# A change to a kernel

A Trainium2 kernel in raw Bass. Each change is traced through the code before it is run; then its result is given, and at the end why.

## The inputs

From the reference program:

~~~python
D_MODEL = 1024
BATCH = 1
SEQ = 512
DEPTH = 1
DEC_BATCH = 8
DEC_SEQ = 4
PAST_LEN = 2048
PAGE_SIZE = 128
HEAD_DIM = 64
D_ATT = D_MODEL
N_ATT_HEADS = D_ATT // HEAD_DIM
D_SSM = D_MODEL
N_SSM_HEADS = D_SSM // HEAD_DIM
N_SSM_GROUPS = 2
D_STATE = 128
CONV_WIDTH = 4
CONV_DIM = D_SSM + 2 * N_SSM_GROUPS * D_STATE
SSD_CHUNK = 128
D_MIX = D_ATT + D_SSM
DILATED_CONFIGS = ((128, 1), (512, 4), (2048, 16))
MAX_WINDOW = 2048
ATT_BLOCK = 128
PEER_HEADS = 8
PEER_NKEYS = 128
PEER_EXPERTS = PEER_NKEYS * PEER_NKEYS
PEER_TOPK = 16
PEER_DKEY = 256
PEER_BLOCK = 128
LN_EPS = 1e-5
RMS_EPS = 1e-5
ALPHA = (2 * DEPTH) ** 0.25
BETA = (8 * DEPTH) ** -0.25
Q_OFF = 0
K_OFF = D_ATT
V_OFF = 2 * D_ATT
Z_OFF = 3 * D_ATT
XBC_OFF = Z_OFF + D_SSM
DT_OFF = XBC_OFF + CONV_DIM
N_IN = DT_OFF + N_SSM_HEADS
kernel_name = 'hybrid_ssd_dilated_peer_step'
~~~

The reference program's inputs, by name, type and shape:

~~~text
x_prompt: float32 [1, 512, 1024]
x_sample: float32 [8, 4, 1024]
cache_k: float32 [1, 8, 2048, 16, 64]
cache_v: float32 [1, 8, 2048, 16, 64]
state_conv: float32 [1, 8, 3, 1536]
state_ssm: float32 [1, 8, 16, 64, 128]
w_in: float32 [1, 1024, 5648]
conv_w: float32 [1, 1536, 4]
conv_b: float32 [1, 1536]
dt_bias: float32 [1, 16]
a_log: float32 [1, 16]
d_skip: float32 [1, 16]
ssm_norm_g: float32 [1, 1024]
w_out: float32 [1, 2048, 1024]
ln1_g: float32 [1, 1024]
ln1_b: float32 [1, 1024]
peer_wq: float32 [1, 1024, 2048]
peer_keys: float32 [1, 2, 128, 128]
peer_u: float32 [1, 16384, 1024]
peer_v: float32 [1, 16384, 1024]
ln2_g: float32 [1, 1024]
ln2_b: float32 [1, 1024]
~~~

## The kernel

This version passes the check below. Parts that the changes do not touch are left out, as marked.

~~~python
import math
from contextlib import ExitStack
import numpy as np
import concourse.bass as bass
from concourse import mybir
F32 = mybir.dt.float32
U32 = mybir.dt.uint32
F32R = mybir.dt.float32r
I32 = mybir.dt.int32
ALU = mybir.AluOpType
ACT = mybir.ActivationFunctionType
AX = mybir.AxisListType
P = 128
D = 1024
DC = D // P
SEQ, NB, NT = 512, 8, 4
NS = NB * NT
TOK = SEQ + NS
HALF = TOK // 2
QT = SEQ // P
TILES = QT + 1
H, E = 16, 64
GR, N = 2, 128
CW = 4
XF = 12
PAST, WIN = 2048, 2048
BLOCK = 128
DILATIONS = ((128, 1), (512, 4), (2048, 16))
KOLD = 96
KEYS = 512 + KOLD * NT
KB = KEYS // P
KALL = KEYS + NT
# ... lines 33 to 41 left out
FOLD = P // NS
RING = 8
SLOTS_S = SLOTS // FOLD
def rows(i):
    return P if i < QT else NS
def sees(dist):
    n = np.zeros(dist.shape, np.int64)
    for window, dil in DILATIONS:
        n += (dist >= 0) & (dist <= window) & (dist % dil == 0)
    return n
def penalty(dist, head):
    slope = 2.0 ** (-8.0 * (head + 1) / H)
    n = sees(dist)
    return np.where(n > 0, -slope * dist + np.log(np.maximum(n, 1)), NEG).astype(np.float32)
# ... lines 56 to 67 stand in the diff
    tri_s = (tri * same).astype(np.float32)
    seq_of = ((l // NT) == np.arange(NB)[None, :]) & (l < NS)
    cols = {
        "fold": np.tile(np.eye(NS, dtype=np.float32), (FOLD, 1)),
        "ident": np.eye(P, dtype=np.float32),
        "ones": np.ones((P, P), np.float32),
        "tri": tri, "ntri": -tri, "hide": np.where(l <= i, 0.0, NEG).astype(np.float32),
        "tri_s": tri_s, "ntri_s": -tri_s, "same_s": same.astype(np.float32),
        "hide_s": np.where((l <= i) & same, 0.0, NEG).astype(np.float32),
        "iota": np.broadcast_to(np.arange(P, dtype=np.float32), (P, P)),
        "seqrow": seq_of.astype(np.float32),
        "seqcol": np.broadcast_to((np.arange(NS)[None, :] // NT == np.arange(NB)[:, None]).reshape(1, -1), (P, NB * NS)),
    }
    at, parts = {}, []
    n = 0
    for name, a in cols.items():
        at[name] = (n, a.shape[1])
        parts.append(a)
        n += a.shape[1]
    return at, np.ascontiguousarray(np.concatenate(parts, 1).astype(np.float32)), prompt_bias, np.ascontiguousarray(sample_bias)
# ... lines 88 to 104 left out
def layer(nc, t):
    ctx = ExitStack()
    with ctx:
# ... lines 108 to 111 left out
        def overlay(at, *dims, kind=F32):
            n = len(overlays)
            with nc.sbuf_tensor(f"under{n}", [P, int(at * KW)], F32):
                with nc.sbuf_tensor(f"overlay{n}", [P, int(np.prod(dims))], kind) as tensor:
# ... lines 116 to 125 left out
        def cut(at, *dims):
            n = int(np.prod(dims))
            assert at * KW + n <= 206 * KW, (at, dims)
            return shaped(arena[:, int(at * KW):int(at * KW) + n], dims)
# ... lines 130 to 137 left out
        ident, ones = const("ident"), const("ones")
        small = lambda at, *dims: cut(6.25 + at / KW, *dims)
        qk = cut(10, 16, TOK)
        vz = cut(44, TILES, 2 * D)
        mixT = cut(84, 16, TOK)
        att = cut(101, QT, D)
        xbc = cut(124, XF, 3 + TOK)
        xc = xbc[:, :, 3:]
        ext = cut(149.75, XF, NB * 7)
        ctail = cut(152.5, XF, 3)
        TPAD = TILES * P
        xraw = overlay(44, DC, TOK)
        dtw_raw, oldconv = overlay(62, DC, H), cut(64, XF, NB * 3)
        dtw = overlay(62.5, DC, H, kind=F32R), overlay(63, DC, H, kind=F32R)
        ratio, ratio_r = cut(66, TILES, H), cut(66.5, TILES, H)
        xs = overlay(84, DC, TPAD, kind=F32R), overlay(104, DC, TPAD, kind=F32R)
        nothing = overlay(67, TPAD - TOK)
        wraw, ws = overlay(153, 4, DC, P), (overlay(169, 4, DC, P, kind=F32R), overlay(185, 4, DC, P, kind=F32R))
# ... lines 156 to 169 stand in the diff
        dt, dA = small(108, TILES, H), small(188, TILES, H)
        tmpa, tmpb = small(268, TILES, H), small(348, TILES, H)
        nmax, den, rden = small(428, 4), small(432, 4), small(436, 4)
        negA = small(440, H)
        eacs, wend, etot = small(456, H), small(472, H), small(488, H)
        wsum = small(504, H)
        stat = small(520, 8)
        dAm, decs = small(528, NB * H), small(656, NB * H)
        bank = ctx.enter_context(nc.psum_tensor("bank", [P, 8, 512], F32))
        consts_in, dtw_in = sem("consts_in"), sem("dtw_in")
        x_in = [sem(f"x_in{s}") for s in range(2)]
        x_hi, x_lo, x_pad = sem("x_hi"), sem("x_lo"), sem("x_pad")
# ... lines 182 to 188 left out
        dve_chain = Steps(sem("dve_chain"))
        act_chain = Steps(sem("act_chain"))
        silu_done = sem("silu_done")
        staged, bias_in = sem("staged"), [sem(f"bias_in{s}") for s in range(2)]
        scores_ready, max_ready = sem("scores_ready"), sem("max_ready")
        attT_ready, attT_kept = sem("attT_ready"), sem("attT_kept")
        stores = [0]
        def store(eng, dst, src):
            eng.dma_start(dst, src).then_inc(stored, 16)
# ... lines 198 to 200 left out
        CHUNK = (WIN - NT) * D // 16
        PIECE = CHUNK // 16
        def copy_cache(sp, side, x):
            src, dst = (("cache_k", "o_ks"), ("cache_vall", "o_vsall"))[side]
            cutout = lambda ap, lo: ap.rearrange("b s d -> b (s d)")[:, bass.ds(x * CHUNK + lo, CHUNK)]\
                .rearrange("b (s n) -> s b n", n=PIECE)
            sp.dma_start(cutout(t[dst], 0), cutout(t[src], NT * D)).then_inc(copied, 16)
# ... lines 208 to 210 left out
        def sp_project(sp):
# ... lines 212 to 216 left out
            with sp.Fori(0, BLOCKS // 4) as x:
                for s in range(4):
                    sp.wait_ge(w_lo, x * 4 + (s + 1))
                    sp.dma_start(wraw[:, s], t["w_in"][bass.ds(x * 4 + s, 1)].rearrange("s p c f -> p (s c) f"))\
                        .then_inc(w_raw[s], 16)
                copy_cache(sp, 0, x)
        def act_consts(act):
            act.dma_start(consts, t["consts"]).then_inc(consts_in, 16)
            for dst, name in ((convw, "conv_w"), (convb, "conv_b"), (dtb, "dt_bias"), (alog, "a_log"), (dskip, "d_skip")):
                act.dma_start(dst, t[name]).then_inc(consts_in, 16)
        def act_project(act):
            for c in range(DC):
                act.wait_ge(x_in[c // 4], 16)
                act.copy(xs[0][:, c, 0:TOK], xraw[:, c]).then_inc(x_hi, 1)
            act.wait_ge(dtw_in, 32)
            act.copy(dtw[0], dtw_raw).then_inc(x_hi, 1)
            def hi(x, s, free):
                act.wait_ge(w_raw[s], x * 16 + 16)
                act.wait_ge(*free)
                act.copy(ws[0][:, s], wraw[:, s]).then_inc(w_hi, 1)
# ... lines 237 to 248 left out
        def pool_project(pool):
            pool.sem_inc(w_lo, 4)
# ... lines 251 to 266 left out
        def pe_project(pe):
            pe.sem_inc(feat_ready, 4)
# ... lines 269 to 276 left out
            with pe.Fori(0, FT // 4) as x:
                for s in range(4):
# ... lines 279 to 281 left out
                    for half in range(2):
                        for c in range(DC):
                            mm = product(pe, bank[:, 2 * (s % 2) + half, 0:HALF], [w[:, s, c] for w in ws],
                                         [v[:, c, half * HALF:(half + 1) * HALF] for v in xs], c == 0, c == DC - 1)
# ... lines 286 to 296 left out
        def dve_project(dve):
            def keep(j, s, dst):
                dve.wait_ge(feat_ready, j + 5)
                dve.tensor_copy(dst.rearrange("p o (h n) -> p (o h) n", h=2),
                                bank[:, 2 * (s % 2):2 * (s % 2) + 2, 0:HALF]).then_inc(feat_kept, 1)
            with dve.Fori(0, XF // 4) as x:
                for s in range(4):
                    keep(x * 4 + s, s, xbc[:, bass.ds(x * 4 + s, 1), 3:3 + TOK])
            dve_ext(dve)
            dve_dt(dve)
            after["conv0"] = dve_chain.base + dve_chain.n
            with dve.Fori(0, 4) as x:
                dve_chain.enter(x, 3 * 2 * CW)
                for s in range(4):
                    keep(x * 4 + (XF + s), s, qk[:, bass.ds(x * 4 + s, 1)])
# ... lines 312 to 314 left out
            with dve.Fori(0, VG // 2) as x:
                for n in range(2 * TILES):
                    s, i = n // TILES, n % TILES
                    dve.wait_ge(rows_ready, x * 10 + (n + 1))
                    dve.tensor_copy(vz[0:rows(i), i, bass.ds(x * 512 + s * 256, 256)], bank[0:rows(i), 4 + n % 2, 0:2 * P]).then_inc(rows_kept, 1)
        after = {}
# ... lines 321 to 346 left out
        def act_dt(act):
            act.wait_ge(dve_chain.sem, after["abs"])
            act.activation(tmpa, tmpa, ACT.Exp, scale=-1.0).then_inc(dt_made, 1)
            act.activation(negA, alog, ACT.Exp).then_inc(dt_made, 1)
            act.wait_ge(dve_chain.sem, after["ratio"])
            act.activation(tmpb, tmpb, ACT.Ln).then_inc(dt_made, 1)
        def dve_ext(dve):
            extv = ext.rearrange("p f (b w) -> p f b w", w=7)
            dve.wait_ge(feat_kept, XF + 2)
# ... lines 356 to 359 left out
            dve_chain.wait(dve)
        def convolve(dve, f, n):
            step = dve_chain
            extv = ext.rearrange("p f (b w) -> p f b w", w=7)
            dve.wait_ge(silu_done, f + 1)
# ... lines 365 to 379 left out
        def silu(act, f):
            act.wait_ge(dve_chain.sem, f * (2 * CW) + (after["conv0"] + 2 * CW))
            n = silu_slot[0] % 3 % 2
            silu_slot[0] += 1
            act.activation(xc[:, bass.ds(f, 1)].rearrange("p o n -> p (o n)"), ctmp[:, n], ACT.Silu).then_inc(silu_done, 1)
        silu_slot = [0]
        def sp_states(sp):
            sp.wait_ge(feat_kept, FT + 2)
            store(sp, t["o_kT"], qk[:, 8:16])
            sp.wait_ge(dve_chain.sem, after["ext"])
# ... lines 390 to 392 left out
            store(sp, t["o_v"].rearrange("(i p) n -> p i n", p=P), vz[:, 0:QT, 0:D])
            sp.dma_start(t["o_vs"], vz[0:NS, QT, 0:D]).then_inc(vs_stored, 16)
# ... lines 395 to 400 left out
        def sp_bias(sp):
# ... lines 402 to 404 left out
            with sp.Fori(1, H // 2) as k:
                for s in range(2):
                    sp.wait_ge(s_free, k * 8 + (4 * s - 4 + 2))
                    sp.dma_start(bst[:, s], t["prompt_bias"][bass.ds(k * 2 + s, 1)].rearrange("h p n -> p (h n)"))\
                        .then_inc(bias_in[s], 16)
                copy_cache(sp, 1, k - 1)
        def pool_stage(pool):
            pool.wait_ge(rows_ready, VG * TILES)
            def pair(p, s):
                for dst, lo in ((qst, 0), (kst, 8)):
                    pool.tensor_copy(dst[:, s], qk[:, bass.ds(p + lo, 1), 0:SEQ].rearrange("p o n -> p (o n)")).then_inc(staged, 1)
# ... lines 416 to 422 left out
        def pe_attend(pe):
            pe.sem_inc(turned, 2)
            pe.sem_inc(pv_done, 2)
            pe.wait_ge(feat_kept, FT + 2)
            pe.wait_ge(rows_kept, VG * TILES + 2)
            pe.wait_ge(dve_chain.sem, after["dA"])
            def scores(n, s, r, i, u):
                if i == 0 and r == 0:
                    pe.wait_ge(staged, pp * 4 + (2 * s + 2))
                pe.wait_ge(s_free, u + 1)
                k = (i + 1) * P
                pe.matmul(bank[:, n % 2, 0:k], qst[E * r:E * r + E, s, i * P:(i + 1) * P], kst[E * r:E * r + E, s, 0:k],
                          start=True, stop=True).then_inc(scores_ready, 1)
            def turn(n, s, r, i, u):
                pe.wait_ge(exp_done, u + 3)
                pe.wait_ge(pt_kept, u + 1)
                for kt in range(i + 1):
                    mm = pe.transpose(bank[:, 2 + n % 2, kt * P:(kt + 1) * P], pst[:, n % 2, kt * P:(kt + 1) * P], ident)
                mm.then_inc(turned, 1)
            def values(n, s, r, i, u):
                pe.wait_ge(pt_kept, u + 3)
                pe.wait_ge(att_kept, u + 1)
                for kt in range(i + 1):
                    mm = pe.matmul(bank[:, 4 + n % 2, 0:E], ptst[:, n % 2, kt * P:(kt + 1) * P],
                                   vz[:, kt, bass.ds(pp * (4 * E) + (2 * s + r) * E, E)], start=(kt == 0), stop=(kt == i))
                mm.then_inc(pv_done, 1)
            with pe.Fori(0, H // 4) as pp:
                us = list(units(pp))
                for n in range(16 + 2):
                    if n < 16:
                        scores(*us[n])
                    if 1 <= n <= 16:
                        turn(*us[n - 1])
# ... lines 456 to 458 left out
            for n in range(2 * QT):
                i, c0 = n // 2, 4 * (n % 2)
                if n >= 2:
                    pe.wait_ge(attT_kept, n - 1)
                for c in range(4):
                    mm = pe.transpose(bank[:, 6 + n % 2, c * P:(c + 1) * P], att[:, i, (c0 + c) * P:(c0 + c + 1) * P], ident)
                mm.then_inc(attT_ready, 1)
        def dve_attend(dve):
            dve.sem_inc(s_free, 2)
            dve.sem_inc(att_kept, 2)
            def bias(n, s, r, i, u):
# ... lines 470 to 474 left out
                dve.scalar_tensor_tensor(sst[:, n % 2, 0:k], bank[:, n % 2, 0:k], E ** -0.5, bst[:, r, SEQ - k:SEQ],
                                         ALU.mult, ALU.add).then_inc(s_free, 1)
                dve.wait_ge(s_free, u + 3)
                dve.tensor_reduce(nmax[:, n % 4:n % 4 + 1], sst[:, n % 2, 0:k], AX.X, ALU.max, negate=True).then_inc(max_ready, 1)
            def norm(n, s, r, i, u):
                dve.wait_ge(exp_done, u + 3)
                dve_chain(dve.reciprocal(rden[:, n % 4:n % 4 + 1], den[:, n % 4:n % 4 + 1]))
                dve_chain.wait(dve)
                dve.wait_ge(pv_done, u + 3)
                dve.tensor_scalar(att[:, i, bass.ds(pp * (4 * E) + (2 * s + r) * E, E)], bank[:, 4 + n % 2, 0:E],
                                  rden[:, n % 4:n % 4 + 1], None, ALU.mult).then_inc(att_kept, 1)
            with dve.Fori(0, H // 4) as pp:
                dve_chain.enter(pp, 16)
                us = list(units(pp))
                for n in range(16 + 2):
                    if n < 16:
                        bias(*us[n])
                    if n >= 2:
                        norm(*us[n - 2])
            dve_chain.leave(H // 4)
        def act_attend(act):
            act.sem_inc(exp_done, 2)
            act.sem_inc(pt_kept, 2)
            def exp(n, s, r, i, u):
# ... lines 499 to 501 left out
                act.activation(pst[:, n % 2, 0:k], sst[:, n % 2, 0:k], ACT.Exp, bias=nmax[:, n % 4:n % 4 + 1],
                               accum_out=den[:, n % 4:n % 4 + 1]).then_inc(exp_done, 1)
            def keep(n, s, r, i, u):
# ... lines 505 to 507 left out
                act.copy(ptst[:, n % 2, 0:k], bank[:, 2 + n % 2, 0:k]).then_inc(pt_kept, 1)
            with act.Fori(0, H // 4) as pp:
                us = list(units(pp))
                for n in range(16 + 1):
                    if n < 16:
                        exp(*us[n])
                    if n >= 1:
                        keep(*us[n - 1])
            for n in range(2 * QT):
                i, c0 = n // 2, 4 * (n % 2)
                act.wait_ge(attT_ready, n + 1)
                act.copy(mixT[:, c0:c0 + 4, i * P:(i + 1) * P], bank[:, 6 + n % 2, :].rearrange("p (c n) -> p c n", c=4)).then_inc(attT_kept, 1)
        k_in = [sem(f"k_in{s}") for s in range(2)]
        v_in = [sem(f"v_in{s}") for s in range(3)]
        vnew_in, qd_ready, k_used, v_used = (sem(n) for n in ("vnew_in", "qd_ready", "k_used", "v_used"))
# ... lines 523 to 547 stand in the diff
                store(sp, t["o_ks"][b, WIN - NT:], ksam[b * NT:(b + 1) * NT])
                store(sp, t["o_vsall"][b, WIN - NT:], vz[b * NT:(b + 1) * NT, QT, 0:D])
            with sp.Fori(1, NB) as b:
                keys_of(b, False)
        def pool_qdiag0(pool):
# ... lines 553 to 558 stand in the diff
            dve.sem_inc(d_biased, 1)
# ... lines 560 to 593 stand in the diff
                    place_q(s, b + 2)
                keep(b - 1)
                rows_out(b)
            place_q(0, 0)
            place_q(1, 1)
            soft(0)
            place_q(0, 2)
            rows_out(0)
            with dve.Fori(0, NB // 2 - 2) as bb:
                dve_chain.enter(bb, 4)
                between(bb * 2 + 1, 1)
                between(bb * 2 + 2, 0)
            dve_chain.leave(NB // 2 - 2)
            between(NB - 3, 1)
            between(NB - 2, 0, False)
# ... lines 609 to 627 stand in the diff
                        act.wait_ge(v_used, b0 * KB + (hi - KB))
                    act.dma_start(dst, t["cache_v"][bass.ds(b0, 1), lo:hi].rearrange("b k p n -> p (b k) n")).then_inc(v_in[n], 16)
                if not first:
                    act.wait_ge(d_pv, b0 + 1)
                act.dma_start(vnew[0:NT], t["o_vs"][bass.ds(b0 * NT, NT)]).then_inc(vnew_in, 16)
            act.wait_ge(vs_stored, 16)
            values_of(0, True)
            act_chain.enter(0, 1)
            exp(0)
            keep(0)
            act_chain.leave(1)
            with act.Fori(0, NB - 1) as x:
                act_chain.enter(x, 1)
                values_of(x + 1, False)
                exp(x + 1)
# ... lines 643 to 669 stand in the diff
                    if kb < KB and kb % 3 == 0:
# ... lines 671 to 687 stand in the diff
                mm = pe.transpose(bank[0:NS, 6 + c // 4, (c % 4) * P:(c % 4 + 1) * P], qk[:, DC + c, SEQ:], ident)
            mm.then_inc(ks_turned, 1)
            pe.wait_ge(ks_kept, 1)
# ... lines 691 to 702 stand in the diff
        class Events:
            def __init__(self, sem, names):
                self.sem, self.counts, n = sem, {}, 0
                for i in range(TILES):
                    for name in names(i):
                        n += 1
                        self.counts[i, name] = n
                self.seen = 0
            def count_done(self, i, name, instruction):
                self.seen += 1
                assert self.counts[i, name] == self.seen, (i, name)
                instruction.then_inc(self.sem, 1)
# ... lines 715 to 732 left out
        xtok, btok = cut(10, D), cut(18, GR, N)
        xdt, xw = cut(20, D), cut(24, D)
        hT = cut(28, 2, D)
        yb, yu = cut(36, D), cut(40, D)
        esb, xsb, msb = cut(153, 2, 4, P), cut(157, 2, 4, P), cut(161, 2, 4, P)
        cbs = cut(165, GR, P)
        normg, zs = cut(166, D), cut(170, D)
        yo = cut(174, D)
        h0, hn = cut(179, 2, D), cut(187, 2, D)
        cm = cut(195, GR, NB, NS)
# ... lines 743 to 745 left out
        def per_head(v, r, heads=H):
            return v.unsqueeze(2).to_broadcast([r, heads, E])
        def by_head(a, r):
            return a[0:r].rearrange("p (h e) -> p h e", e=E)
        def two_banks(b, r):
            return bank[0:r, b:b + 2, :].rearrange("p b (h e) -> p (b h) e", e=E)
        def sp_ssd(sp):
            sp.wait_ge(d_out, 3 + 2 * NB)
# ... lines 754 to 767 left out
        def pool_ssd_run(pool):
            pool.wait_ge(d_out, 3 + 2 * NB)
            pool.wait_ge(dve_chain.sem, after["dA"])
            pool.memset(hT[:, 0], 0.0).then_inc(zeroed, 1)
            for i in range(TILES):
                r, sfx = rows(i), "" if i < QT else "_s"
                if i == QT:
                    pool_ssd.count_done(i, "dam", pool.tensor_tensor(
                        dAm[0:r].rearrange("p (b h) -> p b h", h=H), dA[0:r, i].unsqueeze(1).to_broadcast([r, NB, H]),
                        const("seqrow")[0:r].unsqueeze(2).to_broadcast([r, NB, H]), ALU.mult))
                    for g in range(GR):
                        pool_ssd.count_done(i, f"cmask{g}", pool.tensor_tensor(
                            cm[:, g], xc[:, 10 + g, SEQ:].unsqueeze(1).to_broadcast([P, NB, NS]),
                            const("seqcol").rearrange("p (b n) -> p b n", n=NS), ALU.mult))
                for q in heads4:
# ... lines 783 to 786 left out
                    pool_ssd.count_done(i, f"X{q}", pool.tensor_tensor(
                        xsb[0:r, q % 2, :, 0:r], const("tri" + sfx)[0:r, 0:r].unsqueeze(1).to_broadcast([r, 4, r]),
                        dA[0:r, i, 4 * q:4 * q + 4].unsqueeze(2).to_broadcast([r, 4, r]), ALU.mult))
        def pe_ssd_run(pe):
            pe.wait_ge(d_out, 3 + 2 * NB)
            pe.wait_ge(silu_done, XF + 1)
            for i in range(TILES):
                r, sfx, c0 = rows(i), "" if i < QT else "_s", i * P
                def seg(q):
                    pool_ssd.wait(pe, i, f"X{q}")
                    if q >= 2:
                        act_ssd.wait(pe, i, f"E{q - 2}")
# ... lines 799 to 802 left out
                    pe_ssd.count_done(i, f"seg{q}", pe.matmul(o, ident[0:r, 0:r],
                                  const("hide" + sfx)[0:r, 0:r].unsqueeze(1).to_broadcast([r, 4, r]), start=False, stop=True))
                def intra(q):
                    dve_ssd.wait(pe, i, f"M{q}")
                    for k in range(4):
                        h = 4 * q + k
                        mm = pe.matmul(bank[0:r, 6 + h // 8, (h % 8) * E:(h % 8 + 1) * E], msb[0:r, q % 2, k, 0:r],
                                       xdt[0:r, h * E:(h + 1) * E], start=True, stop=True)
                    pe_ssd.count_done(i, f"y{q}", mm)
                def turn_out(n):
                    dve_ssd.wait(pe, n, "n1")
                    for c in range(8):
                        mm = pe.transpose(bank[:, c // 4, (c % 4) * P:(c % 4) * P + rows(n)], yo[0:rows(n), c * P:(c + 1) * P],
                                          ident[0:rows(n), 0:rows(n)])
                    return mm
# ... lines 818 to 820 left out
                for c in range(8):
                    pe.transpose(bank[0:r, c // 4, (c % 4) * P:(c % 4 + 1) * P], xc[:, c, c0:c0 + r], ident)
                for g in range(GR):
                    mm = pe.transpose(bank[0:r, 2, g * N:(g + 1) * N], xc[:, 8 + g, c0:c0 + r], ident)
                pe_ssd.count_done(i, "x_turned", mm)
                if i == 0:
                    pe.wait_ge(dve_chain.sem, after["dA"])
# ... lines 828 to 876 left out
        def act_ssd_run(act):
            act.wait_ge(d_out, 3 + 2 * NB)
            for i in range(TILES):
# ... lines 880 to 914 left out
                for g in range(GR):
                    act_ssd.count_done(i, f"sq{g}", act.activation(yu[0:r, g * 512:(g + 1) * 512], yb[0:r, g * 512:(g + 1) * 512], ACT.Square,
                                                               accum_out=ssq[0:r, g:g + 1]))
# ... lines 918 to 922 left out
        def dve_ssd_run(dve):
            dve.wait_ge(normg_in, 16)
            dve.wait_ge(consts_in, 96)
            for i in range(TILES):
# ... lines 927 to 930 left out
                dve_chain.wait(dve)
# ... lines 932 to 944 left out
                for q in heads4:
                    act_ssd.wait(dve, i, f"E{q}")
# ... lines 947 to 1073 left out
        def low_h(dve, i):
            for k in range(2):
                dve.wait_ge(h_hi, 2 * i + k + 1)
                hi, lo = (x[:, 4 * k:4 * k + 4, i * P:i * P + rows(i)] for x in hh)
                dve.tensor_tensor(lo, turned_h(i, k), hi.bitcast(F32), ALU.subtract).then_inc(h_lo, 1)
# ... lines 1079 to 1090 left out
        def act_out(act):
            for i in range(TILES):
                act_root(act, i, i)
                for k in range(2):
                    act.wait_ge(h_turned, 2 * i + k + 1)
                    act.copy(hh[0][:, 4 * k:4 * k + 4, i * P:i * P + rows(i)], turned_h(i, k)).then_inc(h_hi, 1)
            act.wait_ge(ln_step.sem, lnm["out", QT])
            for g in range(1, FOLD):
                act.dma_start(h1[g * NS:(g + 1) * NS, QT], h1[0:NS, QT]).then_inc(h_folded, 16)
# ... lines 1100 to 1109 left out
        def sp_query(sp):
# ... lines 1111 to 1115 left out
            with sp.Fori(1, QF // 4) as k:
                for s in range(4):
                    sp.wait_ge(u_lo, k * 4 + (s - 3))
                    sp.dma_start(uraw[s], t["peer_wq"][bass.ds(k * 4 + s, 1)].rearrange("f p c n -> p (f c) n")).then_inc(u_in[s], 16)
        def hi_of(act, s, q):
            act.wait_ge(u_in[s], q * 16 + 16)
            act.copy(us[0][:, s], uraw[s]).then_inc(u_hi, 1)
        def pool_query(pool):
            pool.wait_ge(mixed, TILES)
            pool.memset(sall[:, QT], 0.0).then_inc(sall_zeroed, 1)
            def lo(a, s):
# ... lines 1127 to 1133 left out
        def pe_query(pe):
# ... lines 1135 to 1137 left out
            pe.sem_inc(s_ready, 2)
# ... lines 1139 to 1159 left out
        def act_query(act):
            act.sem_inc(q_kept, 2)
# ... lines 1162 to 1164 left out
            with act.Fori(0, QF // 4) as k:
                for s in range(4):
# ... lines 1167 to 1169 left out
                    act.copy(qT[:, s % 2].rearrange("p (h n) -> p h n", h=2), bank[:, 2 * (s % 2):2 * (s % 2) + 2, 0:HALF]).then_inc(q_kept, 1)
                    hi_of(act, s, k + 1)
        def dve_query(dve):
            dve.sem_inc(s_kept, 4)
            dve.wait_ge(sall_zeroed, 1)
            with dve.Fori(0, QF // 4) as k:
                for s in range(4):
# ... lines 1177 to 1180 left out
                    dve.tensor_copy(sall[0:NS, QT, bass.ds(f, 1)].rearrange("p o n -> p (o n)"), bank[0:NS, 5 + 2 * (s % 2), 0:P]).then_inc(s_kept, 1)
# ... lines 1182 to 1296 left out
        def pool_gather(pool):
# ... lines 1298 to 1301 left out
            for g in range(2 * UROWS):
# ... lines 1303 to 1306 left out
                pool.indirect_dma_start(gring[g % RING], None, table, bass.IndirectOffsetOnAxis(ap=at, axis=0)).then_inc(row_in[g % RING], 16)
        def sp_up(sp):
            for s in range(4):
                sp.sem_inc(a_stored[s], 16)
            for s in range(2):
                sp.sem_inc(slab_stored[s], 16)
            def fetch(a, s, free):
                sp.wait_ge(*free)
                sp.dma_start(uraw[s], t["peer_u"][bass.ds(a, 1)].rearrange("a p c n -> p (a c) n")).then_inc(u_in[s], 16)
            def keep(a, s, g):
                sp.wait_ge(gelu_done, a + 5)
                sp.dma_start(t["act"][bass.ds(g, 1), :, s].rearrange("g p n -> p (g n)"), aring[:, s]).then_inc(a_stored[s], 16)
# ... lines 1319 to 1324 left out
            def keep_slab(n, s):
                sp.wait_ge(g_kept, n * GS + (GS + 2))
                sp.dma_start(t["gate"][bass.ds(n, 1)].rearrange("s p a n -> p (s a) n"), slab[s]).then_inc(slab_stored[s], 16)
# ... lines 1328 to 1348 left out
        def act_up(act):
            act.wait_ge(s_ready, QF + 2)
            act.sem_inc(ch_kept, 1)
            act.sem_inc(gelu_done, 4)
            act.sem_inc(g_kept, 2)
# ... lines 1354 to 1357 left out
            def block(i, shifted):
                for n in range(AHEAD):
# ... lines 1360 to 1362 left out
                    if n == AHEAD - 3:
                        act.wait_ge(topk.sem, shifted)
                        act.activation(cv2, cv2, ACT.Exp).then_inc(gate_exp, 1)
            with act.Fori(0, 2) as i:
                block(i, i * SPARSE_TILE + after["shifted_sparse"])
            with act.Fori(0, DT) as i:
                block(i + 2, i * PER_TILE + after["shifted"])
                act.wait_ge(ch_turned, i + 2)
                act.copy(slotT[:, :, bass.ds(i * P, P)], bank[:, 6, 0:3 * P].rearrange("p (j n) -> p j n", j=3)).then_inc(ch_kept, 1)
            act.wait_ge(topk.sem, after["sparse"])
            for g in range(FOLD):
                for dst, src in ((rowsS, rows4), (gateS, gate4)):
                    act.dma_start(dst[g * NS:(g + 1) * NS], src[0:NS, g * SLOTS_S:(g + 1) * SLOTS_S]).then_inc(folded, 16)
# ... lines 1376 to 1392 left out
        def pe_up(pe):
            pe.sem_inc(ch_turned, 1)
            pe.sem_inc(g_done, 2)
# ... lines 1396 to 1430 left out
        def dot(dve, r, turn, h, w, j):
            dve.wait_ge(row_in[r], turn * 16 + 16)
            dve.scalar_tensor_tensor(gring[r], gring[r], 1.0, h, ALU.mult, ALU.mult, accum_out=w[:, bass.ds(j, 1)]).then_inc(row_done, 1)
        def weighted_row(dve, r, turn, acc, w, j, g):
            dve.wait_ge(row_in[r], turn * 16 + 16)
            dve.wait_ge(row_done, g)
            dve.scalar_tensor_tensor(acc, gring[r], w[:, bass.ds(j, 1)], acc, ALU.mult, ALU.add).then_inc(row_done, 1)
        SLAB_ROWS = SLABS * 4
        def dve_onehots(dve):
            dve.sem_inc(weighted, 8)
            dve.sem_inc(v_lo, 4)
# ... lines 1442 to 1479 left out
        def sp_rows(sp, x, par, k):
            a = x * 8 + (par * GRP + k)
            sp.wait_ge(v_lo, a + 1)
            sp.dma_start(vraw[:, k], t["peer_v"][bass.ds(a, 1)].rearrange("a p n -> p (a n)")).then_inc(vraw_in[k], 16)
        def sp_gelus(sp, x, par):
            g = x * 2 + par
            sp.wait_ge(weighted, g * GRP + 4)
            sp.dma_start(agrp[par], t["act"][bass.ds(g, 1)].rearrange("g p k n -> p (g k) n")).then_inc(a_in[par], 16)
# ... lines 1488 to 1492 left out
        def sp_values(sp):
# ... lines 1494 to 1499 left out
            def group(x, par):
                sp_gelus(sp, x, par)
                sp_gates(sp, x, par)
                for k in range(GRP):
                    sp_rows(sp, x, par, k)
# ... lines 1505 to 1509 left out
        def act_values(act):
            for s in range(4):
                act.wait_ge(a_stored[s], 16 * (GROUPS + 1))
            def pair(x):
                for j in range(8):
# ... lines 1515 to 1517 left out
                    act.copy(vs[0][:, j], vraw[:, k]).then_inc(v_hi, 1)
                    act.wait_ge(weighted, x * 8 + (j + 9))
                    act.copy(ga[0][:, j], prod[j % 2]).then_inc(ga_hi, 1)
# ... lines 1521 to 1530 left out
        def pe_values(pe):
            pe.sem_inc(vp_done, 8)
# ... lines 1533 to 1547 left out
        def dve_values(dve):
            dve.sem_inc(ga_lo, 2)
# ... lines 1550 to 1557 left out
            def pair(x, row):
                for j in range(8):
# ... lines 1560 to 1565 left out
                    dve.tensor_tensor(prod[j % 2].rearrange("p (s n) -> p s n", n=SLAB),
                                      agrp[par][:, k].rearrange("p (s n) -> p s n", n=SLAB),
                                      ggrp[par].rearrange("p (s a n) -> p s a n", a=GRP, n=SLAB)[:, :, k], ALU.mult).then_inc(weighted, 1)
# ... lines 1569 to 1575 left out
            turn = lambda x, i: x * 2 + (done // RING + i // RING)
            def gate_rows(n, w, gates):
                dve.wait_ge(w_gelu, n)
                dve.tensor_tensor(w, w, gates, ALU.mult).then_inc(w_ready, 1)
                dve.wait_ge(w_ready, n)
            with dve.Fori(0, U3_PAIRS) as x:
                pair(x, lambda x, i: dot(dve, i % RING, turn(x, i), h1[:, DT], w3, x * 16 + (done + i)))
            dve.wait_ge(h_folded, 16 * (FOLD - 1))
            with dve.Fori(U3_PAIRS, US_PAIRS) as x:
                pair(x, lambda x, i: dot(dve, i % RING, turn(x, i), h1[:, QT], wS, x * 16 + (i - 16 * U3_PAIRS)))
            dve.wait_ge(acc_zeroed, 2)
            gate_rows(1, w3, gate3)
            with dve.Fori(US_PAIRS, V3_PAIRS) as x:
                pair(x, lambda x, i: weighted_row(dve, i % RING, turn(x, i), acc3, w3, x * 16 + (i - 16 * US_PAIRS), x * 16 + (done + i)))
            dve.wait_ge(folded, 16 * 2 * FOLD)
            gate_rows(2, wS, gateS)
            with dve.Fori(V3_PAIRS, PAIRS) as x:
                pair(x, lambda x, i: weighted_row(dve, i % RING, turn(x, i), accS, wS, x * 16 + (i - 16 * V3_PAIRS), x * 16 + (done + i)))
        ln2_in, y_stored = sem("ln2_in"), [sem(f"y_stored{s}") for s in range(2)]
        unfolded = sem("unfolded")
        lng2, lnb2, hpre2, yres = cut(108, D), cut(112, D), cut(116, 2, D), cut(124, 2, D)
# ... lines 1597 to 1607 left out
        def pe_final(pe):
            pe.wait_ge(row_done, 2 * UROWS)
            for half in range(2):
                mm = pe.matmul(bank[0:NS, 6 + half, :], const("fold"), accS[:, half * 512:(half + 1) * 512], start=True, stop=True)
# ... lines 1612 to 1636 left out
        def _(dve):
            dve.sem_inc(feat_kept, 2)
            dve.sem_inc(rows_kept, 2)
# ... lines 1640 to 1651 left out
        def _(act):
            act.sem_inc(silu_done, 1)
# ... lines 1654 to 1696 left out
def lay_out(a):
    f = {k: np.asarray(v) for k, v in a.items()}
    tok = np.concatenate([f["x_prompt"].reshape(SEQ, D), f["x_sample"].reshape(NS, D)], 0)
    w = f["w_in"][0]
    blocks = lambda m: m.reshape(DC, P, m.shape[1] // P, P).transpose(2, 1, 0, 3)
    qkv_z = np.concatenate([w[:, 4 * D:4 * D + XF * P], w[:, 0:2 * D], w[:, 2 * D:4 * D]], 1)
    across = lambda v: np.broadcast_to(v[None, :], (P, v.shape[0]))
    perseq = lambda m, n: m.transpose(2, 0, 1).reshape(n, P, -1).transpose(1, 0, 2)
    ins = {
        "consts": CONST_TABLE,
        "x": tok,
        "xT": tok.T.reshape(DC, P, TOK).transpose(1, 0, 2),
        "w_in": blocks(qkv_z),
        "w_dt": w[:, -H:].reshape(DC, P, H).transpose(1, 0, 2),
        "state_conv": perseq(f["state_conv"][0], XF),
        "conv_w": f["conv_w"][0].reshape(XF, P, CW).transpose(1, 0, 2),
# ... lines 1713 to 1719 stand in the diff
        "w_out": f["w_out"][0].reshape(16, P, D).transpose(1, 0, 2),
        "ln1_g": across(f["ln1_g"][0]), "ln1_b": across(f["ln1_b"][0]),
        "peer_wq": blocks(f["peer_wq"][0]), "peer_keys": f["peer_keys"][0].transpose(2, 0, 1),
        "peer_u": f["peer_u"][0].reshape(PK, PK, DC, P).transpose(0, 3, 2, 1),
        "peer_v": f["peer_v"][0].reshape(PK, PK, D),
        "peer_rows": f["peer_u"][0],
        "ln2_g": across(f["ln2_g"][0]), "ln2_b": across(f["ln2_b"][0]),
        "cache_k": f["cache_k"][0].reshape(NB, WIN, D), "cache_vall": f["cache_v"][0].reshape(NB, WIN, D),
    }
    return {k: np.ascontiguousarray(v) for k, v in ins.items()}
OUTS = {
    "o_kT": (P, 8, TOK), "o_conv": (P, XF, 3), "o_ext": (P, XF, NB * 7), "o_v": (SEQ, D), "o_vs": (NS, D),
    "o_hp": (N, D), "o_hs": (NB, N, D),
    "o_ks": (NB, WIN, D), "o_vsall": (NB, WIN, D), "o_y": (TOK, D),
}
def kernel(**inputs):
# ... lines 1736 to 1745 left out
    kT = r["o_kT"].transpose(2, 1, 0).reshape(TOK, H, E)
    k_prompt = kT[:SEQ][None, None]
    v_prompt = r["o_v"].reshape(1, 1, SEQ, H, E)
    conv_prompt = r["o_conv"].transpose(2, 1, 0).reshape(1, 1, 3, XF * P)
    ext = r["o_ext"].reshape(P, XF, NB, 7).transpose(2, 3, 1, 0).reshape(NB, 7, XF * P)
    conv_sample = ext[None, :, 4:]
    h_prompt = r["o_hp"].reshape(N, H, E).transpose(1, 2, 0)[None, None]
    h_sample = r["o_hs"].reshape(NB, N, H, E).transpose(0, 2, 3, 1)[None]
    y = r["o_y"]
    return (y[:SEQ].reshape(1, SEQ, D), y[SEQ:].reshape(NB, NT, D), k_prompt, v_prompt, conv_prompt, h_prompt,
            r["o_ks"].reshape(1, NB, WIN, H, E), r["o_vsall"].reshape(1, NB, WIN, H, E), conv_sample, h_sample)
~~~

## The check

Each version is built for the chip and then run in the instruction-level simulator with its race detector on. The run must end, and the outputs must be finite and agree with the reference within bounds. A version can fail by a data race, a semaphore race, a deadlock, NaN or inf, wrong values, a read of memory that it has not written, or a refusal by the build. The simulator fills memory that was never written with NaN and refuses most reads of bytes that still belong to an earlier tile.

## Change 1, to the kernel above

~~~diff
--- before.py
+++ after.py
@@ -56,12 +56,18 @@
 def sample_positions():
     old = (np.arange(KOLD)[:, None] * 16 + np.arange(NT)[None, :]).ravel()
     return np.concatenate([old, np.arange(PAST - 512, PAST)])
+def sample_row(head, t):
+    c = head // 2
+    return 32 * (c % 4) + 8 * (c // 4) + NT * (head % 2) + t
 def constants():
     p, c = np.arange(P)[:, None], np.arange(SEQ)[None, :]
     dist = (SEQ - P) + p - c
     prompt_bias = np.stack([penalty(dist, h) for h in range(H)], 0)
     pos = np.concatenate([sample_positions(), PAST + np.arange(NT)])
-    sample_bias = np.concatenate([penalty(PAST + t - pos[None, :], h) for h in range(H) for t in range(NT)], 0)
+    sample_bias = np.zeros((P, KALL), np.float32)
+    for h in range(H):
+        for t in range(NT):
+            sample_bias[sample_row(h, t)] = penalty(PAST + t - pos, h)
     l, i = np.arange(P)[:, None], np.arange(P)[None, :]
     same = (l // NT == i // NT) & (l < NS) & (i < NS)
     tri = (l <= i).astype(np.float32)
@@ -156,14 +162,15 @@
         ctmp = cut(201, 2, TOK)
         qst, kst = cut(153, 2, SEQ), cut(157, 2, SEQ)
         bst, sst, pst, ptst = cut(161, 2, SEQ), cut(165, 2, SEQ), cut(169, 2, SEQ), cut(173, 2, SEQ)
-        kring = cut(177, 4, KALL)
-        sbias = cut(191.25, KALL)
+        KH = KEYS // 2
+        kring = cut(177, 2, DC, KH)
         vring = cut(153, 6, D)
         vring2 = cut(101, 1, D)
         vnew = cut(105, D)
-        sdec, pdec = cut(109, KALL), cut(113, KALL)
-        ptdec, ptnew = cut(195, KB, 64), cut(197, 64)
-        ksam = cut(202, D)
+        ksam = cut(105, D)[NS:2 * NS]
+        sdec, sbias = cut(109, KALL), cut(112.75, KALL)
+        ptdec, osb, ptnew = cut(116.5, KB, P), cut(120, 2, P), cut(121, P)
+        qflat = [cut(121.5, 272), cut(122.75, 272)]
         convw = small(0, XF, CW)
         convb = small(48, XF)
         dtb, alog, dskip = small(60, H), small(76, H), small(92, H)
@@ -523,25 +530,19 @@
         d_biased, d_max, d_exp, d_scaled, d_turned, d_kept, d_pv, d_out = (
             sem(n) for n in ("d_biased", "d_max", "d_exp", "d_scaled", "d_turned", "d_kept", "d_pv", "d_out"))
         sbias_in, ks_turned, ks_kept = sem("sbias_in"), sem("ks_turned"), sem("ks_kept")
-        ROWS = H * NT
         vslot = [vring[:, s] for s in range(6)] + [vring2[:, 0]]
-        qflat = [cut(197.5 + 2.25 * s, 9 * 64) for s in range(2)]
-        KH = KEYS // 2
-        HR = ROWS // 2
-        osb = cut(118, D)
-        TW = HR + 4 * NT
         d_rows, d_back = sem("d_rows"), sem("d_back")
         def sp_samples(sp):
             sp.wait_ge(rows_kept, VG * TILES + 2)
-            sp.dma_start(sbias[0:ROWS], t["sample_bias"]).then_inc(sbias_in, 16)
+            sp.wait_ge(silu_done, XF + 1)
             def keys_of(b0, first):
-                for c in range(0, DC, 2):
-                    if not (first and c < 4):
-                        sp.wait_ge(k_used, b0 * DC + (c - 2 + 2 * DC))
-                    s = c // 2 % 2
-                    sp.dma_start(kring[:, 2 * s:2 * s + 2, 0:KEYS], t["cache_kT"][bass.ds(b0, 1), c:c + 2].rearrange("b c p n -> p (b c) n"))\
-                        .then_inc(k_in[s], 16)
+                for h in range(2):
+                    if not first:
+                        sp.wait_ge(k_used, b0 * 2 + (h + 3))
+                    sp.dma_start(kring[:, h], t["cache_kT"][bass.ds(b0, 1), h].rearrange("b p c n -> p (b c) n")).then_inc(k_in[h], 16)
             keys_of(0, True)
+            sp.wait_ge(attT_kept, 2 * QT)
+            sp.dma_start(sbias, t["sample_bias"]).then_inc(sbias_in, 16)
             sp.wait_ge(ks_kept, 1)
             sp.wait_ge(vs_stored, 16)
             for b in range(NB):
@@ -553,6 +554,8 @@
             pool.wait_ge(silu_done, XF + 1)
             for s in range(2):
                 pool.memset(qflat[s], 0.0).then_inc(zeroed, 1)
+        def by_chunk(v, r):
+            return v.rearrange("p (g w) -> p g w", w=136)[:, :, 0:P].rearrange("p g (c w) -> p g c w", w=32)[:, :, :, NT * r:NT * r + NT]
         def dve_samples(dve):
             dve.wait_ge(zeroed, 4)
             dve.wait_ge(sbias_in, 16)
@@ -560,34 +563,32 @@
             dve.sem_inc(d_out, 3)
             dve.sem_inc(d_rows, 1)
             def place_q(s, b):
-                dve.wait_ge(k_used, b * DC + DC)
+                dve.wait_ge(k_used, b * 2 + 2)
                 for r in range(2):
-                    dst = qflat[s].rearrange("p (c w) -> p c w", w=72)
-                    dve.tensor_copy(dst[E * r:E * r + E, :, NT * r:NT * r + NT],
-                                    qk[E * r:E * r + E, 0:DC, bass.ds(b * NT + SEQ, NT)]).then_inc(qd_ready, 1)
+                    dve.tensor_copy(by_chunk(qflat[s][E * r:E * r + E], r),
+                                    qk[E * r:E * r + E, 0:DC, bass.ds(b * NT + SEQ, NT)].rearrange("p (g c) n -> p g c n", g=2)).then_inc(qd_ready, 1)
             def soft(b):
-                dve.wait_ge(k_used, b * DC + 3 * DC)
-                dve.wait_ge(d_exp, b + 1)
-                dve_chain(dve.scalar_tensor_tensor(sdec[0:ROWS, 0:KEYS].rearrange("p (h n) -> p h n", h=2), bank[0:ROWS, 0:2, 0:KH],
-                                                   E ** -0.5, sbias[0:ROWS, 0:KEYS].rearrange("p (h n) -> p h n", h=2), ALU.mult, ALU.add))
-                dve.scalar_tensor_tensor(sdec[0:ROWS, KEYS:KALL], bank[0:ROWS, 2, 0:NT], E ** -0.5, sbias[0:ROWS, KEYS:KALL],
+                dve.wait_ge(k_used, b * 2 + 6)
+                dve.wait_ge(d_turned, b + 1)
+                dve_chain(dve.scalar_tensor_tensor(sdec[:, 0:KEYS].rearrange("p (h n) -> p h n", h=2), bank[:, 0:2, 0:KH],
+                                                   E ** -0.5, sbias[:, 0:KEYS].rearrange("p (h n) -> p h n", h=2), ALU.mult, ALU.add))
+                dve.scalar_tensor_tensor(sdec[:, KEYS:KALL], bank[:, 2, 0:NT], E ** -0.5, sbias[:, KEYS:KALL],
                                          ALU.mult, ALU.add).then_inc(d_biased, 1)
                 dve.wait_ge(d_biased, b + 2)
-                dve.tensor_reduce(nmax[0:ROWS, 0:1], sdec[0:ROWS, :], AX.X, ALU.max, negate=True).then_inc(d_max, 1)
-                dve.wait_ge(d_exp, b + 2)
-                dve_chain(dve.reciprocal(rden[0:ROWS, 0:1], den[0:ROWS, 0:1]))
+                dve.tensor_reduce(nmax[:, 0:1], sdec, AX.X, ALU.max, negate=True).then_inc(d_max, 1)
+                dve.wait_ge(d_exp, b + 1)
+                dve_chain(dve.reciprocal(rden[:, 0:1], den[:, 0:1]))
                 dve_chain.wait(dve)
-                dve.tensor_scalar(pdec[0:ROWS, :], pdec[0:ROWS, :], rden[0:ROWS, 0:1], None, ALU.mult).then_inc(d_scaled, 1)
+                dve.tensor_scalar(sdec, sdec, rden[:, 0:1], None, ALU.mult).then_inc(d_scaled, 1)
             def rows_out(b):
                 dve.wait_ge(d_pv, b + 2)
                 dve.wait_ge(d_back, b + 1)
-                dve.tensor_copy(osb[0:HR].rearrange("p (h n) -> p h n", h=2), bank[0:HR, 6:8, :]).then_inc(d_rows, 1)
+                dve.tensor_copy(osb.rearrange("p g n -> p (g n)"), bank[:, 6, 0:2 * P]).then_inc(d_rows, 1)
             def keep(b):
                 dve.wait_ge(d_back, b + 2)
                 for r in range(2):
-                    src = bank[:, 3, 0:DC * TW].rearrange("p (c w) -> p c w", w=TW)
-                    dve.tensor_copy(mixT[E * r:E * r + E, 0:DC, bass.ds(b * NT + SEQ, NT)],
-                                    src[E * r:E * r + E, :, NT * r:NT * r + NT]).then_inc(d_out, 1)
+                    dve.tensor_copy(mixT[E * r:E * r + E, 0:DC, bass.ds(b * NT + SEQ, NT)].rearrange("p (g c) n -> p g c n", g=2),
+                                    by_chunk(bank[E * r:E * r + E, 3, 0:272], r)).then_inc(d_out, 1)
             def between(b, s, more=True):
                 soft(b)
                 if more:
@@ -609,19 +610,17 @@
             between(NB - 1, 1, False)
             keep(NB - 1)
         def act_samples(act):
-            act.sem_inc(d_exp, 1)
             act.sem_inc(d_kept, 1)
             def exp(b):
                 act.wait_ge(d_max, b + 1)
-                act.wait_ge(d_turned, b + 1)
-                act.activation(pdec[0:ROWS, :], sdec[0:ROWS, :], ACT.Exp, bias=nmax[0:ROWS, 0:1], accum_out=den[0:ROWS, 0:1]).then_inc(d_exp, 1)
+                act.activation(sdec, sdec, ACT.Exp, bias=nmax[:, 0:1], accum_out=den[:, 0:1]).then_inc(d_exp, 1)
             def keep(b):
                 act.wait_ge(d_turned, b + 2)
                 act.wait_ge(d_pv, b + 1)
-                act_chain(act.copy(ptdec, bank[:, 4, 0:KB * ROWS].rearrange("p (k n) -> p k n", n=ROWS)))
-                act.copy(ptnew[0:NT], bank[0:NT, 5, 0:ROWS]).then_inc(d_kept, 1)
+                act_chain(act.copy(ptdec, bank[:, 4:6, :].rearrange("p b n -> p (b n)")[:, 0:KEYS].rearrange("p (k n) -> p k n", n=P)))
+                act.copy(ptnew[0:NT], bank[0:NT, 5, 3 * P:4 * P]).then_inc(d_kept, 1)
             act.wait_ge(ks_turned, 1)
-            act.copy(ksam[0:NS].rearrange("p (b n) -> p b n", b=2), bank[0:NS, 6:8, :]).then_inc(ks_kept, 1)
+            act.copy(ksam.rearrange("p (b n) -> p b n", b=2), bank[0:NS, 6:8, :]).then_inc(ks_kept, 1)
             def values_of(b0, first):
                 for n, (lo, hi, dst) in enumerate(((0, 3, vring[:, 0:3]), (3, 6, vring[:, 3:6]), (6, 7, vring2))):
                     if not first:
@@ -643,27 +642,31 @@
                 keep(x + 1)
             act_chain.leave(NB - 1)
         def pe_samples(pe):
-            pe.sem_inc(k_used, 2 * DC)
+            pe.sem_inc(k_used, 4)
             pe.sem_inc(d_turned, 1)
             pe.sem_inc(d_pv, 1)
             pe.sem_inc(d_back, 1)
             def scores(b, s):
                 pe.wait_ge(qd_ready, b * 2 + 2)
                 pe.wait_ge(d_biased, b + 1)
+                def group(c):
+                    return slice(32 * (c % 4), 32 * (c % 4) + 32), qflat[s][:, c * 32:(c + 1) * 32], c < 4, c >= 4
                 for c in range(DC):
-                    if c % 2 == 0:
-                        pe.wait_ge(k_in[c // 2 % 2], b * 32 + 16 * (c // 4 + 1))
-                    lhsT = qflat[s][:, c * 64:c * 64 + ROWS]
-                    pe.matmul(bank[0:ROWS, 2, 0:NT], lhsT, qk[:, DC + c, bass.ds(b * NT + SEQ, NT)], start=(c == 0), stop=(c == DC - 1))
-                    pe.matmul(bank[0:ROWS, 0, 0:KH], lhsT, kring[:, c % 4, 0:KH], start=(c == 0), stop=(c == DC - 1))
-                    pe.matmul(bank[0:ROWS, 1, 0:KH], lhsT, kring[:, c % 4, KH:KEYS], start=(c == 0), stop=(c == DC - 1)).then_inc(k_used, 1)
+                    q, w, first, last = group(c)
+                    pe.matmul(bank[q, 2, 0:NT], w, qk[:, DC + c, SEQ + b * NT:SEQ + (b + 1) * NT], start=first, stop=last)
+                for h in range(2):
+                    pe.wait_ge(k_in[h], b * 16 + 16)
+                    for c in range(DC):
+                        q, w, first, last = group(c)
+                        mm = pe.matmul(bank[q, h, 0:KH], w, kring[:, h, c], start=first, stop=last)
+                    mm.then_inc(k_used, 1)
             def tail(b, s):
                 pe.wait_ge(d_scaled, b + 1)
                 pe.wait_ge(d_kept, b + 1)
                 for kb in range(KB):
-                    turn = pe.matmul if kb == 0 else pe.transpose
-                    turn(bank[:, 4, kb * ROWS:(kb + 1) * ROWS], pdec[0:ROWS, kb * P:(kb + 1) * P], ident[0:ROWS, 0:ROWS])
-                pe.transpose(bank[0:NT, 5, 0:ROWS], pdec[0:ROWS, KEYS:KALL], ident[0:ROWS, 0:ROWS]).then_inc(d_turned, 1)
+                    turn = pe.matmul if kb % 4 == 0 else pe.transpose
+                    turn(bank[:, 4 + kb // 4, kb % 4 * P:(kb % 4 + 1) * P], sdec[:, kb * P:(kb + 1) * P], ident)
+                pe.transpose(bank[0:NT, 5, 3 * P:4 * P], sdec[:, KEYS:KALL], ident).then_inc(d_turned, 1)
                 pe.wait_ge(d_kept, b + 2)
                 pe.wait_ge(d_rows, b + 1)
                 for kb in range(KB + 1):
@@ -671,17 +674,16 @@
                         pe.wait_ge(v_in[kb // 3], b * 16 + 16)
                     if kb == KB - 1:
                         pe.wait_ge(vnew_in, b * 16 + 16)
-                    for half in range(2):
-                        m, n = slice(half * HR, (half + 1) * HR), slice(half * 512, (half + 1) * 512)
-                        w, v = (ptdec[:, kb, m], vslot[kb][:, n]) if kb < KB else (ptnew[0:NT, m], vnew[0:NT, n])
-                        mm = pe.matmul(bank[0:HR, 6 + half, :], w, v, start=(kb == 0), stop=(kb == KB))
+                    for j in range(4):
+                        w, v = (ptdec[:, kb], vslot[kb]) if kb < KB else (ptnew[0:NT], vnew[0:NT])
+                        mm = pe.matmul(bank[32 * j:32 * j + 32, 6, 0:2 * P].rearrange("p (g n) -> p g n", g=2), w[:, 32 * j:32 * j + 32],
+                                       v.rearrange("p (g n) -> p g n", g=2)[:, :, j * P:(j + 1) * P], start=(kb == 0), stop=(kb == KB))
                     mm.then_inc(v_used, 1) if kb < KB else mm.then_inc(d_pv, 1)
             def turn_out(b):
                 pe.wait_ge(d_rows, b + 2)
                 pe.wait_ge(d_out, b * 2 + 3)
-                for c in range(DC):
-                    lo = c * TW - 2 * NT * (c % 4)
-                    mm = pe.matmul(bank[:, 3, lo:lo + HR], osb[0:HR, c * P:(c + 1) * P], ident[0:HR, 0:HR], start=True, stop=True)
+                for g in range(2):
+                    mm = pe.matmul(bank[:, 3, g * P:(g + 1) * P], osb[:, g], ident, start=True, stop=True)
                 mm.then_inc(d_back, 1)
             pe.wait_ge(attT_kept, 2 * QT)
             for c in range(DC):
@@ -691,12 +693,10 @@
             scores(0, 0)
             scores(1, 1)
             tail(0, 0)
-            with pe.Fori(0, NB // 2 - 1) as bb:
-                for r in range(2):
-                    b = bb * 2 + (r + 1)
-                    scores(b + 1, r)
-                    turn_out(b - 1)
-                    tail(b, 1 - r)
+            for b in range(1, NB - 1):
+                scores(b + 1, (b + 1) % 2)
+                turn_out(b - 1)
+                tail(b, b % 2)
             turn_out(NB - 2)
             tail(NB - 1, 1)
             turn_out(NB - 1)
@@ -1713,7 +1713,7 @@
         "conv_b": f["conv_b"][0].reshape(XF, P).T,
         "dt_bias": across(f["dt_bias"][0]), "a_log": across(f["a_log"][0]), "d_skip": across(f["d_skip"][0]),
         "prompt_bias": PROMPT_BIAS, "sample_bias": SAMPLE_BIAS,
-        "cache_kT": f["cache_k"][0][:, sample_positions()].transpose(0, 2, 3, 1).reshape(NB, DC, P, KEYS),
+        "cache_kT": f["cache_k"][0][:, sample_positions()].transpose(0, 2, 3, 1).reshape(NB, DC, P, 2, KEYS // 2).transpose(0, 3, 2, 1, 4),
         "cache_v": f["cache_v"][0][:, sample_positions()].reshape(NB, KB, P, D),
         "ssm_norm_g": across(f["ssm_norm_g"][0]),
         "state_ssm": f["state_ssm"][0].transpose(0, 3, 1, 2).reshape(NB, N, D),
~~~

### Trace

1. Hunks in order.
   - `sample_row` and a 128-row `sample_bias`.
   - SBUF moves or resizes: `kring`, `sbias`, `ksam`, `ptdec`, `osb`, `ptnew`, `qflat`. `pdec` goes.
   - `sp_samples`: key loads become two halves per sequence, with a `silu_done` wait and an `attT_kept` wait.
   - `by_chunk` is new and serves `place_q` and `keep`.
   - `soft` works on 128 rows and in place. `rows_out` reads bank 6.
   - ACT: the initial `d_exp` increment is gone, `exp` is in place, and copies come from banks 4 and 5.
   - PE: `k_used` starts at 4. Scores go per quadrant into banks 0, 1, 2, PV into bank 6, turn-out into bank 3. The loop is a Python range.
   - Host: `cache_kT` is relaid.

2. Layout, at 256 floats per KiB. KEYS = 896, KH = 448, KALL = 900.
   - `kring` = 2·8·448 = 7168 floats = 28 KiB, 177..205.
   - `sdec` 109..112.52, `sbias` 112.75..116.27, `ptdec` 116.5..120, `osb` 120..121, `ptnew` 121..121.5.
   - `qflat` 121.5..122.56 and 122.75..123.81; `xbc` starts at 124.
   - `vring2` 101..105; `vnew` 105..109 on partitions 0..3; `ksam` on the same columns, partitions 32..63. None of these live buffers intersect.

3. Does the first key load trample something? Its second half, 191..205, covers old `ws` bytes and `ctmp` (201..205.25). `rows_kept` at VG·TILES+2 follows the last row products. `silu_done >= XF+1` (one initial increment plus 12) follows the last read of `ctmp`. The attention buffers end at 177.

4. `sbias` lies inside `att` (101..117). `sp.wait_ge(attT_kept, 2 * QT)` needs all eight ACT copies, each after its transposes, so `att` is dead. `ksam` is written after `ks_turned`, and PE waits on the same eight before it turns. SP has issued all of `sp_bias` by then, so the wait starves nothing.

5. `qflat` lies inside old `xs[1]` (104..124). `silu_done` alone does not prove the row products have stopped reading `xs`. The old `qflat` (197.5..202) lay over `ws[1]` slot 3, which the projection's products also read, and `pool_stage` opens with `rows_ready >= VG * TILES`. The call order is left out. Memsets placed after `pool_stage` would be ordered, and the old placement needed the same order.

6. Query columns. `by_chunk` puts (g, c, r, t) at 136g + 32c + 4r + t. Chunk 5, r = 1, t = 2 gives 136+32+4+2 = 174. The weight block for chunk 5 is columns 160..191, so this is row 14 of quadrant 1, row 46. `sample_row(11, 2)` = 32+8+4+2 = 46. Chunk 7 ends at 239, inside 256. All other columns are zero from the memset, so unused rows have score 0, bias 0, sum 900: finite.

7. Score groups. Quadrant c%4 receives chunk c with start and c+4 with stop. Does one start wipe another quadrant's bits? The Trainium skill's PSUM page puts the zero region at bank × written quadrants, so 32-row outputs stay independent. Output widths 448 and 4 fit one bank.

8. `k_used`: after `scores(b)` it is 2b+6. `soft(b)` asks b·2+6. `place_q(b)` asks 2b+2, which is `scores(b-2)`. `keys_of(b0)` half h asks 2b0+h+3: b0 = 1, h = 0 asks 4, yet the needed value after half 0 of `scores(0)` is 4+1 = 5.

9. Correction to step 8: the code is `b0 * 2 + (h + 3)` = 2+0+3 = 5 for b0 = 1, h = 0, and 6 for h = 1. For b0 = 7 it is 17 and 18, and `scores(6)` ends at 18. `k_in[h]` at b·16+16 matches one load per half per sequence.

10. Softmax chain. `soft(b)` waits `d_turned >= b+1`, with one initial, so `tail(b-1)` has read `sdec`. `exp(b)` waits `d_max >= b+1` and rewrites `sdec`; DVE waits `d_exp >= b+1`, matching the removed initial increment. Scaling then increments `d_scaled`, which PE awaits. `nmax` and `den` are reused only after that round trip. Two chain steps per `soft` give 4 for each `between` pair.

11. Turned probabilities. kb 0..3 fill bank 4; kb 4..6 fill bank 5 to column 384; the new keys take 384..511 on partitions 0..3. ACT flattens banks 4 and 5 and takes 896 columns, all written, then the last 128. The next `tail` waits `d_kept >= b+2`, above both copies.

12. PV. Quadrant j takes weights 32j..32j+31 and values at g·512 + 128j, so g = 0 is chunk j and g = 1 chunk 4+j. Start occurs only at kb = 0, stop at the new-key product. `v_used` rises once per kb and `d_pv` once per sequence. `d_rows >= b+1` protects bank 6. The earlier `ksam` copy from bank 6 is covered by `ks_kept`.

13. Turn-out. `osb[:, g]` against `ident` gives column 128g + 32j + 8g + 4r + t = 136g + 32j + 4r + t, exactly `by_chunk`. The greatest column read is 239, below the written 256. Two starts in bank 3 clear bits but keep data. `d_back` and `d_out` (3 + 2b before `turn_out(b)`) match.

14. Cycle check. PE runs scores 0, 1, tail 0, then for b = 1..6 scores(b+1), `turn_out(b-1)`, tail(b). `scores(2)` needs only `soft(1)`'s bias step, which needs `tail(0)`'s transposes. `keep(0)` needs `turn_out(0)`, which needs `rows_out(0)`, already ahead on DVE. At b = 6, `scores(7, 1)` uses `place_q(1, 7)` from `between(5, 1)`. No cycle appears.

15. Host layout: (NB, DC, P, 2, KH) transposed to (NB, 2, P, DC, KH) agrees with the `b p c n` view.

16. Is `ksam` read late? Its stores are DMAs issued before the keys of sequence 1. `mixT` is 34 KiB, 84..118, and its upper chunks, written in the SSD phase, cover 105..109. The ordering wait on `stored`, if any, would be in the left-out parts of `sp_ssd` or the SSD writers. This stays open.

17. Counts, indices and value maps agree. The riskiest new access is the `ksam` overlay: its write is closed by `attT_kept` before `ks_turned`, while its store's end was left open in step 16. A data race there is the leading alternative. The forecast is a pass.

Verdict before the run: it passes the check (chance of passing: 66 in 100).

### Result

The version passed the check. It also gave the right result on a Trainium2 chip.

## Why change 1 passed

A near version was refused by the build:

~~~text
AssertionError: matmul with a register-addressed operand needs every operand at partition 0; out starts at partition 32
  line 1674, in layer: @block.tensor
  line 1678, in _: pe_samples(pe)
  line 699, in pe_samples: scores(b + 1, r)
  line 656, in scores: pe.matmul(bank[q, 2, 0:NT], w, qk[:, DC + c, bass.ds(b * NT + SEQ, NT)], start=first, stop=last)
~~~

From that version to this one:

~~~diff
--- before.py
+++ after.py
@@ -654,5 +654,5 @@
                 for c in range(DC):
                     q, w, first, last = group(c)
-                    pe.matmul(bank[q, 2, 0:NT], w, qk[:, DC + c, bass.ds(b * NT + SEQ, NT)], start=first, stop=last)
+                    pe.matmul(bank[q, 2, 0:NT], w, qk[:, DC + c, SEQ + b * NT:SEQ + (b + 1) * NT], start=first, stop=last)
                 for h in range(2):
                     pe.wait_ge(k_in[h], b * 16 + 16)
@@ -694,10 +694,8 @@
             scores(1, 1)
             tail(0, 0)
-            with pe.Fori(0, NB // 2 - 1) as bb:
-                for r in range(2):
-                    b = bb * 2 + (r + 1)
-                    scores(b + 1, r)
-                    turn_out(b - 1)
-                    tail(b, 1 - r)
+            for b in range(1, NB - 1):
+                scores(b + 1, (b + 1) % 2)
+                turn_out(b - 1)
+                tail(b, b % 2)
             turn_out(NB - 2)
             tail(NB - 1, 1)
~~~

The easiest break is the new quadrant output. `group(c)` sends chunks 0..3 to partitions 0, 32, 64 and 96, and `pe.matmul(bank[q, 2, 0:NT], ...)` takes its moving operand from `qk` at a column that depends on the sequence `b`. The message states the builder's rule: a matmul with a register-addressed operand needs every operand at partition 0. In the near version `b` came from `pe.Fori`, so `bass.ds(b * NT + SEQ, NT)` was a register address. Chunk 0 starts at partition 0; chunk 1 gives exactly "out starts at partition 32". The trace names the loop's `scores(b + 1, r)`, so the earlier `scores(0, 0)` and `scores(1, 1)`, with plain integers, had already built.

Here `for b in range(1, NB - 1):` makes every `b` an integer and the column a static slice. The PE waits become constants too, and `(b + 1) % 2` and `b % 2` keep the old slot alternation. The kernel before the change could use `Fori` because its scores went to `bank[0:ROWS, ...]`, at partition 0.

Values hold as well: the skill's PSUM page clears written-bits per bank and written quadrant, so one quadrant's start spares the others. Column 136g + 32c + 4r + t is the same in `place_q` and `keep`, and `sample_row` gives the matching row, 32c + 8g + 4r + t, which is that column less 128g.

The trace in hindsight. The forecast was right, but no step tested register addressing against the new start partitions; step 1 only noted the Python range. Steps 6, 7 and 13 carry the value argument.

Step 8 is false: "b0 = 1, h = 0 asks 4"; the code asks 2+0+3 = 5, as step 9 says. Step 14 is false: "needs only `soft(1)`'s bias step". `scores(2)` also waits `qd_ready` at 6, from `place_q(0, 2)`, and `soft(1)` queues behind `rows_out(0)`, which needs all of `tail(0)`. No cycle results.

Step 5 rested on an unprinted call order, and step 16 left its question open. The passing check reported no race on either.

To carry over. When matmul outputs move from partition 0 to other quadrants, check each such matmul for an operand addressed by a loop register; this builder accepts that only with every operand at partition 0.
